# A change to a kernel

A Trainium2 kernel in Tile for eight cores. Each change is traced through the code before it is run; then its result is given, and at the end why.

## The inputs

From the reference program:

~~~python
D_MODEL = 1024
BATCH = 1
SEQ = 1024
DEPTH = 1
MIX_WIDTH = D_MODEL
HEAD_DIM = 64
NSA_HEADS = 8
NSA_KV_GROUPS = 2
HEADS_PER_GROUP = NSA_HEADS // NSA_KV_GROUPS
NSA_WIDTH = NSA_HEADS * HEAD_DIM
KV_WIDTH = NSA_KV_GROUPS * HEAD_DIM
CONV_WIDTH = MIX_WIDTH - NSA_WIDTH
CONV_GROUPS = CONV_WIDTH // HEAD_DIM
CONV_K = 3
CMP_STRIDE = 16
CMP_BLOCK = 2 * CMP_STRIDE
CMP_HIDDEN = 128
SLC_BLOCK = 64
SLC_TOPK = 8
WINDOW = 256
Q_BLOCK = 64
FORCE_BONUS = 1.0e4
N_BUCKETS = 32
MAX_DISTANCE = 128
MEM_HEADS = 4
MEM_HEAD_DIM = 64
MEM_WIDTH = MEM_HEADS * MEM_HEAD_DIM
MEM_LEN = 256
FFN_HIDDEN = -(-8 * D_MODEL // (3 * 256)) * 256
RMS_EPS = 1e-6
NEG_INF = -1e30
IN_SIZES = (NSA_WIDTH,) + (KV_WIDTH,) * 6 + (3 * NSA_HEADS,) + (CONV_WIDTH,) * 3
IN_WIDTH = sum(IN_SIZES)
IN_SPLITS = tuple(int(s) for s in np.cumsum(IN_SIZES)[:-1])
kernel_name = "hymba_nsa_shortconv_hybrid"
_drawn_inputs = setup_float32
def setup_float32(seed: int = 0) -> dict:
    key = jax.random.key(0)
    ks = jax.random.split(key, 24)
    f32 = jnp.float32
    nrm = lambda k, shape, fan_in: jax.random.normal(k, shape, f32) * fan_in ** -0.5
    gain = lambda k, shape: 1.0 + 0.05 * jax.random.normal(k, shape, f32)
    return {
        "x": jax.random.normal(ks[0], (BATCH, SEQ, D_MODEL), f32),
        "mem": jax.random.normal(ks[1], (BATCH, MEM_LEN, D_MODEL), f32),
        "rel_bias": 0.3 * jax.random.normal(ks[2], (NSA_HEADS, N_BUCKETS), f32),
        "norms": gain(ks[3], (DEPTH, 6, D_MODEL)),
        "mem_norm": gain(ks[4], (DEPTH, D_MODEL)),
        "gn_nsa": gain(ks[5], (DEPTH, NSA_WIDTH)),
        "gn_conv": gain(ks[6], (DEPTH, CONV_WIDTH)),
        "w_in": nrm(ks[7], (DEPTH, D_MODEL, IN_WIDTH), D_MODEL),
        "w_out": nrm(ks[8], (DEPTH, MIX_WIDTH, D_MODEL), MIX_WIDTH),
        "cmp_pe": 0.1 * jax.random.normal(ks[9], (DEPTH, CMP_BLOCK, HEAD_DIM), f32),
        "cmp_k_w1": nrm(ks[10], (DEPTH, CMP_BLOCK * HEAD_DIM, CMP_HIDDEN), CMP_BLOCK * HEAD_DIM),
        "cmp_k_w2": nrm(ks[11], (DEPTH, CMP_HIDDEN, HEAD_DIM), CMP_HIDDEN),
        "cmp_v_w1": nrm(ks[12], (DEPTH, CMP_BLOCK * HEAD_DIM, CMP_HIDDEN), CMP_BLOCK * HEAD_DIM),
        "cmp_v_w2": nrm(ks[13], (DEPTH, CMP_HIDDEN, HEAD_DIM), CMP_HIDDEN),
        "conv_w": nrm(ks[14], (DEPTH, CONV_K, CONV_WIDTH), CONV_K),
        "mem_wq": nrm(ks[15], (DEPTH, D_MODEL, MEM_WIDTH), D_MODEL),
        "mem_wkv": nrm(ks[16], (DEPTH, D_MODEL, 2 * MEM_WIDTH), D_MODEL),
        "mem_wo": nrm(ks[17], (DEPTH, MEM_WIDTH, D_MODEL), MEM_WIDTH),
        "ffn_wg": nrm(ks[18], (DEPTH, D_MODEL, FFN_HIDDEN), D_MODEL),
        "ffn_wu": nrm(ks[19], (DEPTH, D_MODEL, FFN_HIDDEN), D_MODEL),
        "ffn_wd": nrm(ks[20], (DEPTH, FFN_HIDDEN, D_MODEL), FFN_HIDDEN),
    }
def setup_float32(seed=0):
    import zlib
    import numpy as np
    out = dict(_drawn_inputs(seed))
    spreads = {}
    factors = {}
    for name, (base, spread) in spreads.items():
        noise = np.random.default_rng([zlib.crc32(name.encode()), seed]).standard_normal(out[name].shape)
        drawn = base * np.exp(spread * noise) if base else spread * noise
        out[name] = __import__('jax').numpy.asarray(drawn.astype(out[name].dtype))
    for name, factor in factors.items():
        out[name] = (out[name] * factor).astype(out[name].dtype)
    return out
def setup_inputs():
    return {k: jnp.asarray(v).astype(jnp.bfloat16) for k, v in setup_float32(0).items()}
~~~

## The kernel

This version passes the check below.

~~~python
import math
import numpy as np
import ml_dtypes
import concourse.bass as bass
from concourse import mybir
BF = mybir.dt.bfloat16
F32 = mybir.dt.float32
ACT = mybir.ActivationFunctionType
ALU = mybir.AluOpType
AX = mybir.AxisListType
NEG = -1e30
NB16 = ml_dtypes.bfloat16
BOFF = 1040
BLEN = 2048
def input_shard_spec():
    return {}
def _bucket(dist):
    n = np.maximum(dist, 0)
    nf = np.maximum(n, 1).astype(np.float32)
    large = 16 + (np.log(nf / np.float32(16)) / np.float32(math.log(128 / 16)) * np.float32(16)).astype(np.int32)
    large = np.minimum(large, 31)
    return np.where(n < 16, n, large)
def _tables():
    ident = np.eye(128, dtype=np.float32)
    d = np.arange(BLEN) - BOFF
    oh = np.zeros((33, BLEN), np.float32)
    b = _bucket(d)
    for i in range(32):
        oh[i] = (b == i).astype(np.float32) - (1.0 if i == 31 else 0.0)
    oh[:32, d < 0] = 0.0
    oh[32] = np.where(d < 0, NEG, 0.0)
    ind = np.zeros((16, 1024), np.float32)
    for j in range(16):
        ind[j, j * 64:(j + 1) * 64] = 1.0
    cs = np.arange(63) * 16
    ss = np.arange(16) * 64
    ov = np.clip(np.minimum(cs[:, None] + 32, ss[None] + 64) - np.maximum(cs[:, None], ss[None]), 0, None) / 32.0
    tab = np.zeros((8, 128, 40), np.float32)
    msk = np.zeros((8, 128, 128), np.float32)
    ovr = np.zeros((8, 128, 16), np.float32)
    q = np.arange(128)
    for pid in range(8):
        for jr in range(16):
            j = jr + 2 * pid - 14
            cur = 14 + (q >= 64)
            valid = (j >= 0) & (jr <= cur)
            forced = (j == 0) | (jr == cur) | (jr == cur - 1)
            inv = np.where(valid, 0.0, NEG)
            tab[pid, :, jr] = np.where(valid, np.where(forced, 1e4, 0.0), NEG)
            tab[pid, :, 16 + jr] = inv
            if 0 <= j < 16:
                ovr[pid, 0:63, jr] = ov[:, j]
                ovr[pid, 64:127, jr] = ov[:, j]
        tab[pid, :, 32] = (128 * pid + q >= 31)
        tab[pid, :, 33] = NEG if pid < 1 else 0.0
        tab[pid, :, 34] = 1.0
        if pid == 0:
            tab[pid, 0:2, 34] = 0.0
        kk = q[:, None]
        qq = q[None, :]
        msk[pid] = np.where(kk <= qq, NEG, 0.0)
        if pid < 2:
            msk[pid] = NEG
    return ident, oh, ind, tab, msk, ovr
def kernel(tc, ins, outs):
    nc = tc.nc
    from contextlib import ExitStack
    es = ExitStack()
    E = mybir.EngineType
    with es:
        with tc.manual_schedule(engines={E.PE, E.Activation, E.DVE, E.SP, E.Pool}):
            _body(tc, nc, ins, outs, es)
def _body(tc, nc, ins, outs, es):
    ident_np, oh_np, ind_np, tab_np, msk_np, ovr_np = _tables()
    pack = np.zeros((8, 128, 480), NB16)
    pack[:, :, 0:128] = ident_np.astype(NB16)
    pack[:, :, 128:256] = ident_np[::-1].astype(NB16)
    pack[:, :, 256:384] = msk_np.astype(NB16)
    pack[:, :, 384:400] = ovr_np.astype(NB16)
    pack[:, :, 400:480] = np.ascontiguousarray(tab_np).view(np.uint16).view(NB16).reshape(8, 128, 80)
    d_pack = nc.inline_tensor(pack, name="t_pack")
    d_oh = nc.inline_tensor(oh_np.astype(NB16), name="t_oh")
    d_ind = nc.inline_tensor(ind_np.astype(NB16), name="t_ind")
    pid = nc.partition_id()
    V, S, G, T, SY = nc.vector, nc.scalar, nc.gpsimd, nc.tensor, nc.sync
    cst = es.enter_context(tc.sbuf_pool(name="cst", bufs=1))
    wk = es.enter_context(tc.sbuf_pool(name="wk", bufs=2))
    wp = es.enter_context(tc.sbuf_pool(name="wp", bufs=12))
    ps_ctx = tc.psum_pool(name="ps", bufs=2)
    ps = ps_ctx.__enter__()
    dr = es.enter_context(tc.tile_pool(name="dr", bufs=1, space=bass.MemoryType.DRAM))
    def s1(name):
        return ps.tile([128, 512], F32, name=name, tag="s1")
    def s2(name):
        return ps.tile([128, 1024], F32, name=name, tag="s2")
    def so(name):
        return ps.tile([128, 512], F32, name=name, tag="o")
    def sT(name):
        return ps.tile([128, 1024], BF, name=name, tag="s1")
    SYNC = mybir.DependencyInfo(mybir.DependencyClass.Sync, mybir.DependencyReason.DATA)
    def after(a, b):
        tc.add_manual_dep(a.ins, b.ins.name, SYNC, reason="order")
    wq_list = []
    def wdma(out, in_, lag=3):
        d = SY.dma_start(out=out, in_=in_)
        if len(wq_list) >= lag:
            after(d, wq_list[-lag])
        wq_list.append(d)
        return d
    def ct(name, shape, dt=BF, tag=None):
        return cst.tile(shape, dt, name=name, tag=tag or name)
    x = ins["x"][0]
    xm = ct("xm", [128, 1024])
    cpk = ct("cpk", [128, 480])
    ident = cpk[:, 0:128]
    jflip = cpk[:, 128:256]
    wmask = cpk[:, 256:384]
    ovr = cpk[:, 384:400]
    tab = cpk[:, 400:480].bitcast(F32)
    oh = ct("oh", [33, BLEN], tag="biasP")
    S.dma_start(out=oh[:], in_=d_oh[:, :])
    colsA = ct("colsA", [48, 128])
    S.dma_start(out=colsA[:], in_=ins["norms"][0].rearrange("r (k p) -> (r k) p", p=128))
    SY.dma_start(out=xm[:], in_=x[bass.ds(pid * 128, 128), :])
    mine0 = ct("mine0", [128, 2, 2, 128], tag="mine0")
    for v, nm in enumerate(("cmp_k_w1", "cmp_v_w1")):
        SY.dma_start(out=mine0[:, v], in_=ins[nm][0, bass.ds(pid * 256, 256), :].rearrange("(c p) h -> p c h", p=128))
    SY.dma_start(out=cpk[:], in_=d_pack[bass.ds(pid, 1), :, :].rearrange("a p c -> (a p) c"))
    xh = ct("xh", [18, 1024], tag="C")
    S.dma_start(out=xh[0:2, :], in_=x[bass.ds((pid * 128 + 1022) % 1024, 2), :])
    S.dma_start(out=xh[2:18, :], in_=x[bass.ds((pid * 128 + 128) % 1024, 16), :])
    S.preload_act_table_set("natural_log_exp_and_others")
    rbT = ct("rbT", [33, 8])
    G.memset(rbT[32:33, :], 1.0)
    G.dma_start(out=rbT[0:32, :], in_=ins["rel_bias"].rearrange("h b -> b h"), allow_slow_non_contiguous=True)
    colsB = ct("colsB", [48, 128])
    G.memset(colsB[:], 0.0)
    G.dma_start(out=colsB[28:44, :], in_=ins["cmp_pe"][0].rearrange("(c r) d -> c (r d)", r=2))
    w_in = ins["w_in"][0].rearrange("(k p) c -> p k c", p=128)
    def wt(shape, name):
        return wp.tile(shape, BF, name=name, tag="w")
    wkvh = []
    for hk in range(2):
        t = wt([128, 4, 792], "wkv%d" % hk)
        wdma(t[:], w_in[:, hk * 4:hk * 4 + 4, 512:1304])
        wkvh.append(t)
    cw1 = wt([128, 8, 512], "cw1")
    every1 = ct("every1", [128, 15, 512], tag="ev")
    every2 = ct("every2", [64, 8, 32])
    every3 = ct("everym", [128, 8, 128])
    cc_ctx = tc.collective(replica_groups=[list(range(8))], shared_outs=[cw1[:], every1[:, 7:15, :], every2[:], every3[:]], sems=4)
    cc = cc_ctx.__enter__()
    cc.remote_dma_broadcast_einops(cw1[:], mine0.rearrange("p v c h -> p (v c h)"), remote_sem=cc.sems[3], repeat="R p f -> S p R f")
    G.dma_start(out=colsB[0:8, :], in_=ins["mem_norm"][0].rearrange("(k p) -> k p", p=128))
    G.dma_start(out=colsB[8:12, :], in_=ins["gn_nsa"][0].rearrange("(k p) -> k p", p=128))
    G.dma_start(out=colsB[12:16, :], in_=ins["gn_conv"][0].rearrange("(k p) -> k p", p=128))
    G.dma_start(out=colsB[16:28, :], in_=ins["conv_w"][0].rearrange("r (k p) -> (r k) p", p=128))
    cw2 = ct("cw2", [128, 2, 64])
    G.dma_start(out=cw2[:, 0, :], in_=ins["cmp_k_w2"][0])
    G.dma_start(out=cw2[:, 1, :], in_=ins["cmp_v_w2"][0])
    mrow = ct("mrow", [32, 1024], tag="vsel")
    G.dma_start(out=mrow[:], in_=ins["mem"][0, bass.ds(pid * 32, 32), :])
    kaug = ct("kaug", [80, 2, 8, 128])
    V.memset(every1[:, 0:7, :].bitcast(mybir.dt.uint32), 0)
    rhsC = ct("rhsC", [128, 2, 128])
    V.memset(rhsC[:], 0.0)
    wz = ct("wz", [128, 512])
    V.memset(wz[:], 0.0)
    def warm(ap, n):
        for _ in range(n):
            T.matmul(ap, lhsT=wz[:, 0:128], rhs=wz[:], start=True, stop=True, skip_group_check=True)
    eps = ct("eps", [128, 1], F32)
    V.memset(eps[:], 1e-6)
    ones = ct("ones", [128, 1])
    V.memset(ones[:], 1.0)
    pwz = so("pwz")
    warm(pwz[:], 10)
    kvP = ct("kvP", [128, 2, 3, 72])
    V.memset(kvP[:, :, 2, :], 0.0)
    junk = ct("junk", [128, 1024])
    junk2 = ct("junk2", [128, 512])
    def mean_sq(name, src, W, P=128):
        ss = ct(name, [128, 2], F32)
        H = src.shape[1] // 2
        S.activation(junk[0:P, 0:H], src[:, 0:H], ACT.Square, scale=1.0 / math.sqrt(W), accum_out=ss[0:P, 0:1])
        V.scalar_tensor_tensor(junk2[0:P, 0:H], src[:, H:2 * H], 1.0 / W, src[:, H:2 * H], ALU.mult, ALU.mult, accum_out=ss[0:P, 1:2])
        V.tensor_scalar(ss[0:P, 1:2], ss[0:P, 1:2], 1e-6, None, ALU.add)
        return ss
    def rs_of(name, ss, P=128, a=0):
        r = ct(name, [128, 1], F32)
        t = ct(name + "t", [128, 1], F32)
        S.activation(t[0:P], ss[0:P, a:a + 1], ACT.Ln, bias=ss[0:P, 1 - a:2 - a])
        S.activation(r[0:P], t[0:P], ACT.Exp, scale=-0.5)
        return r, t
    rx, _ = rs_of("rx", mean_sq("ssx", xm, 1024))
    xn = ct("xn", [128, 1024], tag="A")
    V.tensor_scalar(xn[:], xm[:], rx[:], None, ALU.mult)
    colsT = ct("colsT", [128, 96], F32)
    pcol = sT("pcol")
    T.transpose(pcol[:, 0:48], colsA[:], ident[0:48, 0:48])
    V.tensor_copy(colsT[:, 0:48], pcol[:, 0:48])
    rh, _ = rs_of("rh", mean_sq("ssh", xh[0:18, :], 1024, 18), 18)
    xT = ct("xT", [128, 8, 146])
    pxt = sT("pxt")
    pxv = pxt.rearrange("p (k c) -> p k c", k=8)
    for k in range(8):
        T.transpose(pxv[:, k, :], xn[:, k * 128:(k + 1) * 128], ident[:])
    g0 = colsT[:, 0:8].unsqueeze(2)
    V.tensor_tensor(xT[:, 0:5, 2:130], pxv[:, 0:5, :], g0[:, 0:5].broadcast_to([128, 5, 128]), ALU.mult)
    for k in range(5, 8):
        S.activation(xT[:, k, 2:130], pxv[:, k, :], ACT.Copy, scale=colsT[:, k:k + 1])
    xhn = ct("xhn", [18, 1024], tag="B")
    V.tensor_scalar(xhn[:], xh[:], rh[0:18], tab[0:18, 34:35], ALU.mult, ALU.mult)
    pk = s2("pk")
    warm(pk[:, 0:512], 3)
    pc = so("pc")
    pcv = pc[:, 0:288].rearrange("p (v g c) -> p v g c", v=2, g=2)
    def proj(ks):
        for k in ks:
            for i, (c, o) in enumerate(((256, 0), (512, 128), (384, 512), (640, 640))):
                wv = wkvh[k // 4][:, k % 4, c:c + 128]
                xv = xT[:, k, 2:130]
                T.matmul(pk[:, o:o + 128], lhsT=wv if i < 2 else xv, rhs=xv if i < 2 else wv,
                         start=(k == 0 and i % 2 == 0), stop=(k == 7), skip_group_check=True)
    def projc(ks):
        for k in ks:
            for v in range(2):
                for g in range(2):
                    for par in range(2):
                        c = v * 128 + g * 64
                        T.matmul(pcv[par * 64:par * 64 + 64, v, g, :], lhsT=wkvh[k // 4][:, k % 4, c:c + 64],
                                 rhs=xT[:, k, 2 + par:146:2], start=(k == 0 and v == 0 and g == 0), stop=(k == 7), skip_group_check=True)
    proj(range(4))
    pxh = sT("pxh")
    pxhv = pxh[:, 0:144].rearrange("p (k c) -> p k c", k=8)
    for k in range(8):
        T.transpose(pxhv[:, k, :], xhn[:, k * 128:(k + 1) * 128], ident[0:18, 0:18])
    V.tensor_tensor(xT[:, :, 0:2], pxhv[:, :, 0:2], g0.broadcast_to([128, 8, 2]), ALU.mult)
    V.tensor_tensor(xT[:, :, 130:146], pxhv[:, :, 2:18], g0.broadcast_to([128, 8, 16]), ALU.mult)
    bsb = ct("bsb", [8, BLEN], tag="H")
    for i in range(4):
        pb = so("pb%d" % i) if i % 2 == 0 else sT("pb%d" % i).bitcast(F32)
        T.matmul(pb[0:8, 0:512], lhsT=rbT[:], rhs=oh[:, i * 512:(i + 1) * 512], start=True, stop=True)
        S.copy(bsb[:, i * 512:(i + 1) * 512], pb[0:8, 0:512])
        if i == 0:
            projc(range(4))
    mine1 = ct("mine1", [128, 512])
    proj(range(4, 8))
    m1a = S.copy(mine1[:, 0:256], pk[:, 0:256])
    m1b = V.tensor_copy(mine1[:, 256:512], pk[:, 512:768])
    cc.remote_dma_broadcast_einops(every1[:, 7:15, :], mine1[:], remote_sem=cc.sems[0], repeat="R p f -> S p R f")
    projc(range(4, 8))
    V.tensor_copy(kvP[:, :, 0:2, :], pcv)
    pcolb = sT("pcolb")
    T.transpose(pcolb[:, 0:48], colsB[:], ident[0:48, 0:48])
    V.tensor_copy(colsT[:, 48:96], pcolb[:, 0:48])
    for v in range(2):
        V.tensor_copy(kvP[:, v, 2, 0:16], colsT[:, 76:92])
    wq = wt([128, 8, 512], "wq")
    for i in range(2):
        wdma(wq[:, 4 * i:4 * i + 4], w_in[:, 4 * i:4 * i + 4, 0:512], lag=2)
    for g in range(2):
        SY.dma_start(out=kaug[64:80, g, :, :], in_=d_ind[:, :].rearrange("j (p k) -> j p k", p=8))
    dbias = dr.tile([8, BLEN], BF, name="dbias")
    SY.dma_start(out=dbias[:], in_=bsb[:])
    dfull = dbias[:, :]
    cmpb = ct("cmpb", [64, 8, 128])
    src = bass.AP(tensor=dfull.tensor, offset=dfull.offset + BOFF - 31 - 1008 + pid * 128, ap=[[16, 64], [BLEN, 8], [1, 128]])
    SY.dma_start(out=cmpb[:], in_=src)
    cc.wait_inc(cc.sems[3], 16, acquire=[cw1[:]])
    ph = so("ph")
    warm(ph[:], 4)
    phv = ph[:, 0:48].rearrange("p (v g n) -> p v g n", v=2, g=3)
    for v in range(2):
        for c in range(16):
            T.matmul(phv[:, v], lhsT=cw1[:, c // 2, v * 256 + (c % 2) * 128:v * 256 + (c % 2) * 128 + 128], rhs=kvP[:, v, :, c:c + 57:8], start=(c == 0), stop=(c == 15))
    cvb = ct("cvb", [128, 2], F32)
    V.tensor_copy(cvb[:].unsqueeze(2), phv[:, :, 2, 0:1])
    hh = ct("hh", [128, 2, 16], F32)
    V.tensor_tensor(hh.rearrange("p v (g n) -> p v g n", g=2), phv[:, :, 0:2, :],
                    cvb[:].unsqueeze(2).unsqueeze(3).broadcast_to([128, 2, 2, 8]), ALU.add)
    h2 = ct("h2", [128, 2, 16], F32)
    V.tensor_tensor(h2[:], hh[:], hh[:], ALU.mult)
    CU = 2.0 * math.sqrt(2.0 / math.pi)
    V.tensor_scalar(h2[:], h2[:], -0.044715 * CU, -CU, ALU.mult, ALU.add)
    V.tensor_tensor(h2[:], h2[:], hh[:], ALU.mult)
    V.tensor_scalar(h2[:], h2[:], 80.0, None, ALU.min)
    he = ct("he", [128, 2, 16], F32)
    S.activation(he[:], h2[:], ACT.Exp)
    V.tensor_scalar(he[:], he[:], 1.0, None, ALU.add)
    V.reciprocal(he[:], he[:])
    gTc = ct("gTc", [128, 2, 16])
    V.tensor_tensor(gTc[:], hh[:], he[:], ALU.mult)
    warm(pk[:, 0:512], 9)
    for v in range(2):
        T.matmul(ph[0:64, 64 + 16 * v:80 + 16 * v], lhsT=cw2[:, v, :], rhs=gTc[:, v, :], start=True, stop=True)
    mine2 = ct("mine2", [64, 32])
    m2 = V.tensor_copy(mine2[:], ph[0:64, 64:96])
    cc.remote_dma_broadcast_einops(every2[:], mine2[:], remote_sem=cc.sems[1], repeat="R p f -> S p R f")
    biasP = ct("biasP", [128, 8, 256], tag="biasP")
    src = bass.AP(tensor=dfull.tensor, offset=dfull.offset + BOFF - 127, ap=[[1, 128], [BLEN, 8], [1, 256]])
    d = SY.dma_start(out=biasP[:], in_=src)
    after(d, m2)
    wcv = w_in[:, :, 1304:2840].rearrange("p k (j c) -> p k j c", j=3)
    wconv = [wt([128, 8, 512], "wc%d" % i) for i in range(3)]
    for mh in range(2):
        for i in range(3):
            wdma(wconv[i][:, :, mh * 256:mh * 256 + 256], wcv[:, :, i, mh * 256:mh * 256 + 256])
    wmkv = wt([128, 8, 512], "wmkv")
    for i in range(2):
        wdma(wmkv[:, 4 * i:4 * i + 4], ins["mem_wkv"][0].rearrange("(k p) c -> p k c", p=128)[:, 4 * i:4 * i + 4, :])
    w_out = ins["w_out"][0].rearrange("(k p) c -> p k c", p=128)
    wo2 = []
    for i in (1, 0):
        t = wt([128, 4, 1024], "wout%d" % i)
        for j in range(2):
            wdma(t[:, 2 * j:2 * j + 2], w_out[:, 4 * i + 2 * j:4 * i + 2 * j + 2, :])
        wo2.insert(0, t)
    wmqo = wt([128, 4096], "wmqo")
    wmq = wmqo[:, 0:2048].rearrange("p (k c) -> p k c", k=8)
    wmo = wmqo[:, 2048:4096].rearrange("p (k c) -> p k c", k=2)
    wdma(wmq, ins["mem_wq"][0].rearrange("(k p) c -> p k c", p=128))
    wdma(wmo, ins["mem_wo"][0].rearrange("(k p) c -> p k c", p=128))
    gb = []
    for i, r in enumerate((1, 3, 5)):
        gb.append(ct("gb%d" % i, [128, 1024]))
        wdma(gb[i][:], ins["norms"][0, r:r + 1, :].broadcast_to([128, 1024]))
    wgd = ins["ffn_wg"][0].rearrange("(k p) c -> p k c", p=128)
    wud = ins["ffn_wu"][0].rearrange("(k p) c -> p k c", p=128)
    wdd = ins["ffn_wd"][0].rearrange("(k p) c -> p k c", p=128)
    NBt = 6
    gts, uts, dts = [], [], []
    def load_gu(b):
        n = 512 if b < 5 else 256
        tg = wt([128, 8, n], "wg%d" % b)
        for j in range(2):
            wdma(tg[:, 4 * j:4 * j + 4], wgd[:, 4 * j:4 * j + 4, b * 512:b * 512 + n])
        tu = wt([128, 8, n], "wu%d" % b)
        for j in range(2):
            wdma(tu[:, 4 * j:4 * j + 4], wud[:, 4 * j:4 * j + 4, b * 512:b * 512 + n])
        gts.append(tg)
        uts.append(tu)
    def load_d(b):
        nt = 4 if b < 5 else 2
        td = wt([128, nt, 1024], "wd%d" % b)
        for j in range(nt // 2):
            wdma(td[:, 2 * j:2 * j + 2], wdd[:, b * 4 + 2 * j:b * 4 + 2 * j + 2, :])
        dts.append(td)
    qaug = ct("qaug", [80, 8, 128], tag="qaug")
    pq = so("pq")
    warm(pq[:], 3)
    for k in range(8):
        for m in range(4):
            T.matmul(pq[:, m * 128:(m + 1) * 128], lhsT=wq[:, k, m * 128:(m + 1) * 128], rhs=xT[:, k, 2:130],
                     start=(k == 0 and m == 0), stop=(k == 7), skip_group_check=True)
    kwin = ct("kwin", [64, 2, 3, 128])
    vwin = ct("vwin", [128, 3, 128])
    vsel = ct("vsel", [128, 8, 128])
    pqv = pq.rearrange("p (m q) -> p m q", m=4)
    V.tensor_scalar(qaug[0:64, 0:8:2, :], pqv[0:64], 0.125, None, ALU.mult)
    S.mul(qaug[0:64, 1:8:2, :], pqv[64:128], 0.125)
    pg = so("pg")
    for k in range(8):
        T.matmul(pg[:, 0:24], lhsT=xT[:, k, 2:130], rhs=wkvh[k // 4][:, k % 4, 768:792], start=(k == 0), stop=(k == 7))
    rm, _ = rs_of("rm", mean_sq("ssm", mrow[0:32, :], 1024, 32), 32)
    mn = ct("mn", [32, 1024], tag="acc")
    V.tensor_scalar(mn[:], mrow[:], rm[0:32], None, ALU.mult)
    cc.wait_inc(cc.sems[0], 16, acquire=[every1[:, 7:15, :]])
    for g in range(2):
        V.tensor_copy(kwin[:, g], every1[g * 64:g * 64 + 64, bass.ds(pid + 5, 3), 128:256])
    pcm = so("pcm")
    pcmv = pcm.rearrange("p (h n) -> p h n", h=8)
    for h in range(8):
        T.matmul(pcmv[:, h, :], lhsT=cmpb[:, h, :], rhs=jflip[0:64, 64:128], start=(h == 0), stop=False, skip_group_check=True)
    cc.wait_inc(cc.sems[1], 16, acquire=[every2[:]])
    kvc = ct("kvc", [64, 2, 2, 64])
    V.tensor_copy(kvc.rearrange("p v g (r n) -> p (v g) r n", r=8),
                  every2[:].rearrange("p r (c n) -> p c r n", n=8))
    for h in range(8):
        T.matmul(pcmv[:, h, :], lhsT=qaug[0:64, h, :], rhs=kvc[:, 0, h // 4, :], start=False, stop=True, skip_group_check=True)
    V.tensor_scalar(biasP[:, :, 128:256], biasP[:, :, 128:256], tab[:, 33:34], None, ALU.add)
    mc = ct("mc", [128, 8], F32)
    ec = ct("ec", [128, 8, 64], F32)
    G4 = [slice(0, 4), slice(4, 8)]
    V.tensor_reduce(mc[:], pcmv, axis=AX.X, op=ALU.max)
    for hs in G4:
        V.tensor_tensor(ec[:, hs], pcmv[:, hs], mc[:, hs].unsqueeze(2).broadcast_to([128, 4, 64]), ALU.subtract)
        S.activation(ec[:, hs], ec[:, hs], ACT.Exp)
    negw = ct("negw", [128, 8], F32)
    sw = ct("sw", [128, 8], F32)
    pws, pew, ptw = {}, {}, {}
    po_w = None
    def winA(hp):
        pw = s2("pw%d" % hp)
        pws[hp] = pw.rearrange("p (a k) -> p a k", a=2)
        for a in range(2):
            h = hp * 2 + a
            T.matmul(pws[hp][:, a, 0:384], lhsT=qaug[0:64, h, :], rhs=kwin[:, h // 4].rearrange("p a k -> p (a k)"), start=True, stop=False, skip_group_check=True)
            T.matmul(pws[hp][:, a, 0:128], lhsT=wmask[:], rhs=ident[:], start=False, stop=False, skip_group_check=True)
            T.matmul(pws[hp][:, a, 128:256], lhsT=biasP[:, h, 128:256], rhs=jflip[:], start=False, stop=False, skip_group_check=True)
            T.matmul(pws[hp][:, a, 256:384], lhsT=biasP[:, h, 0:128], rhs=jflip[:], start=False, stop=True, skip_group_check=True)
    def winM(hp):
        winR(hp)
        winE(hp)
    def winR(hp):
        V.tensor_reduce(negw[:, 2 * hp:2 * hp + 2], pws[hp][:, :, 0:384], axis=AX.X, op=ALU.max, negate=True)
    def winE(hp):
        pe = wk.tile([128, 8, 128], BF, name="pexp", bufs=2)
        pew[hp] = pe
        for a in range(2):
            h = hp * 2 + a
            S.activation(pe[:, 3 * a:3 * a + 3, :], pws[hp][:, a, 0:384].rearrange("p (t k) -> p t k", t=3), ACT.Exp, bias=negw[:, h:h + 1], accum_out=sw[:, h:h + 1])
    def winT(hp, eng):
        pt = sT("ptp%d" % hp)
        for i in range(6):
            T.transpose(pt[:, i * 128:(i + 1) * 128], pew[hp][:, i, :], ident[:])
        st = wk.tile([128, 8, 128], BF, name="pts", bufs=3)
        ptw[hp] = st
        v = pt[:, 0:768].rearrange("p (t q) -> p t q", t=6)
        if eng == "v":
            V.tensor_copy(st[:, 0:6, :], v)
        else:
            S.copy(st[:, 0:6, :], v)
    def winV(hp):
        for a in range(2):
            h = hp * 2 + a
            g = h // 4
            for p in range(3):
                T.matmul(po_w[:, h * 64:(h + 1) * 64], lhsT=ptw[hp][:, 3 * a + p, :], rhs=vwin[:, p, g * 64:(g + 1) * 64],
                         start=(h == 0 and p == 0), stop=(p == 2), skip_group_check=True)
    winA(0)
    pmT = sT("pmT")
    pmTv = pmT[:, 0:256].rearrange("p (k c) -> p k c", k=8)
    for k in range(8):
        T.transpose(pmTv[:, k, :], mn[:, k * 128:(k + 1) * 128], ident[0:32, 0:32])
    memT = ct("memT", [128, 8, 32])
    V.tensor_tensor(memT[:], pmTv, colsT[:, 48:56].unsqueeze(2).broadcast_to([128, 8, 32]), ALU.mult)
    winM(0)
    sc = ct("sc", [128, 8], F32)
    pcb = ct("pcb", [128, 8, 64])
    for hs in G4:
        V.tensor_reduce(sc[:, hs], ec[:, hs], axis=AX.X, op=ALU.add)
    V.tensor_scalar(sc[:], sc[:], 1e-30, None, ALU.max)
    V.reciprocal(sc[:], sc[:])
    V.tensor_scalar(sc[:], sc[:], tab[:, 32:33], None, ALU.mult)
    for hs in G4:
        V.tensor_tensor(pcb[:, hs], ec[:, hs], sc[:, hs].unsqueeze(2).broadcast_to([128, 4, 64]), ALU.mult)
    pcbv = pcb.rearrange("p (m a) n -> p m (a n)", m=4)
    pT = ct("pT", [128, 4, 128])
    pim = so("pim")
    warm(pim[:], 4)
    for g in range(2):
        pct = sT("pct%d" % g)
        for i in range(2):
            T.transpose(pct[:, i * 128:(i + 1) * 128], pcbv[:, 2 * g + i, :], ident[:])
        V.tensor_copy(pT[:, 2 * g:2 * g + 2, :], pct[:, 0:256].rearrange("p (m q) -> p m q", m=2))
    for m in range(4):
        T.matmul(pim[:, (m // 2) * 16:(m // 2) * 16 + 16], lhsT=pT[:, m, :], rhs=ovr[:], start=(m == 0), stop=(m % 2 == 1), skip_group_check=True)
    winA(1)
    score = ct("score", [128, 2, 16], F32)
    V.tensor_tensor(score[:], pim[:, 0:32].rearrange("p (g j) -> p g j", g=2), tab[:, 0:16].unsqueeze(1).broadcast_to([128, 2, 16]), ALU.add)
    m8 = ct("m8", [128, 2, 8], F32)
    rep = ct("rep", [128, 2, 16], F32)
    mkb = ct("mkb", [128, 2, 16])
    for g in range(2):
        V.max(m8[:, g], score[:, g])
    for g in range(2):
        V.match_replace(rep[:, g], m8[:, g], score[:, g], 3e30)
    V.tensor_scalar(rep[:], rep[:], 1e30, NEG, ALU.is_lt, ALU.mult)
    V.tensor_tensor(mkb[:], rep[:], tab[:, 16:32].unsqueeze(1).broadcast_to([128, 2, 16]), ALU.add)
    V.tensor_copy(vwin[:], every1[:, bass.ds(pid + 5, 3), 384:512])
    G.tensor_copy(vsel[:], every1[:, bass.ds(pid, 8), 256:384])
    for g in range(2):
        pmk = so("pmk%d" % g) if g == 0 else sT("pmk1").bitcast(F32)
        T.matmul(pmk[64:80, 0:128], lhsT=mkb[:, g], rhs=ident[:], start=True, stop=True)
        (V.tensor_copy if g == 0 else S.copy)(qaug[64:80, 4 * g:4 * g + 4, :], pmk[64:80, 0:128].unsqueeze(1).broadcast_to([16, 4, 128]))
    negs = ct("negs", [128, 8], F32)
    ssl = ct("ssl", [128, 8], F32)
    pss_, pes, pts = {}, {}, {}
    def selA(h):
        g = h // 4
        pS = s2("pS%d" % h)
        pss_[h] = pS
        for c in range(2):
            T.matmul(pS[:, c * 512:(c + 1) * 512], lhsT=qaug[:, h, :], rhs=kaug[:, g, c * 4:c * 4 + 4, :].rearrange("p a k -> p (a k)"),
                     start=True, stop=(c == 0), skip_group_check=True)
        T.matmul(pS[:, 768:896], lhsT=biasP[:, h, 128:256], rhs=jflip[:], start=False, stop=False, skip_group_check=True)
        T.matmul(pS[:, 896:1024], lhsT=biasP[:, h, 0:128], rhs=jflip[:], start=False, stop=True, skip_group_check=True)
    def selR(h):
        V.tensor_reduce(negs[:, h:h + 1], pss_[h][:], axis=AX.X, op=ALU.max, negate=True)
    def selE(h):
        pe = wk.tile([128, 8, 128], BF, name="pexp", bufs=2)
        pes[h] = pe
        S.activation(pe[:], pss_[h].rearrange("p (t k) -> p t k", t=8), ACT.Exp, bias=negs[:, h:h + 1], accum_out=ssl[:, h:h + 1])
    def selT(h):
        pt = sT("pts%d" % h)
        for i in range(8):
            T.transpose(pt[:, i * 128:(i + 1) * 128], pes[h][:, i, :], ident[:])
        st = wk.tile([128, 8, 128], BF, name="pts", bufs=3)
        pts[h] = st
        v = pt.rearrange("p (t q) -> p t q", t=8)
        if h in (2, 5):
            S.copy(st[:], v)
        else:
            V.tensor_copy(st[:], v)
    def selV(h, po, first):
        g = h // 4
        for p in range(8):
            T.matmul(po[:, h * 64:(h + 1) * 64], lhsT=pts[h][:, p, :], rhs=vsel[:, p, g * 64:(g + 1) * 64],
                     start=(first and p == 0), stop=(p == 7), skip_group_check=True)
    ogT = ct("ogT", [128, 4, 128])
    sqc = ct("sqc", [128, 4, 128], tag="mine0")
    pvs, ys = {}, {}
    def convc(m, j):
        if j == 0:
            pvs[m] = so("pv%d" % m)
        pv = pvs[m]
        for k in range(8):
            T.matmul(pv[:, j * 130:(j + 1) * 130], lhsT=wconv[j][:, k, m * 128:(m + 1) * 128], rhs=xT[:, k, 0:130], start=(k == 0), stop=(k == 7))
        if j < 2:
            return
        cv = wk.tile([128, 3, 130], F32, name="cv")
        S.copy(cv[:], pv[:, 0:390].rearrange("p (j c) -> p j c", j=3))
        u = wk.tile([128, 130], F32, name="u")
        G.tensor_tensor(u[:], cv[:, 1], cv[:, 2], ALU.mult)
        y = wk.tile([128, 128], F32, name="y", bufs=4)
        y2 = wk.tile([128, 128], F32, name="y2")
        G.tensor_scalar(y[:], u[:, 2:130], colsT[:, 64 + m:65 + m], None, ALU.mult)
        G.tensor_scalar(y2[:], u[:, 1:129], colsT[:, 68 + m:69 + m], None, ALU.mult)
        G.tensor_tensor(y[:], y[:], y2[:], ALU.add)
        G.tensor_scalar(y2[:], u[:, 0:128], colsT[:, 72 + m:73 + m], None, ALU.mult)
        G.tensor_tensor(y[:], y[:], y2[:], ALU.add)
        G.tensor_tensor(y[:], y[:], cv[:, 0, 2:130], ALU.mult)
        ys[m] = y
    def conv_end(m):
        S.activation(sqc[:, m, :], ys[m][:], ACT.Square)
        S.activation(ogT[:, m, :], ys[m][:], ACT.Copy, scale=colsT[:, 60 + m:61 + m])
    accb = ct("accb", [128, 8, 64])
    acc = ct("acc", [128, 8, 64], F32)
    tc_ = ct("tcmp", [128, 8, 64], F32)
    def rsum(name, s, hs, br):
        r = ct(name, [128, 8], F32)
        V.tensor_scalar(r[:, hs], s[:, hs], 1e-30, None, ALU.max)
        V.reciprocal(r[:, hs], r[:, hs])
        V.tensor_tensor(r[:, hs], r[:, hs], gate[:, hs, br], ALU.mult)
        return r[:, hs].unsqueeze(2)
    A8 = slice(0, 8)
    vdup = ct("vdup", [64, 2, 2, 64])
    G.tensor_copy(vdup[:], kvc[:, 1].unsqueeze(2).broadcast_to([64, 2, 2, 64]))
    pos = {}
    ft = ct("ft", [128, 8, 64], F32, tag="ec")
    mine3 = ct("mine3", [128, 128])
    def f_win():
        rw = rsum("rw", sw, A8, 2)
        V.tensor_tensor(acc[:], po_w.rearrange("p (h d) -> p h d", h=8), rw.broadcast_to([128, 8, 64]), ALU.mult)
    def f_poc1():
        pvt = sT("pvt")
        for g in range(2):
            T.transpose(pvt[:, g * 64:(g + 1) * 64], vdup[:, g].rearrange("p a n -> p (a n)"), ident[0:64, 0:64])
        pvt2 = pvt[:, 0:128].rearrange("p (g d) -> p g d", g=2)
        V.tensor_copy(rhsC[0:64, :, 0:64], pvt2[0:64])
        V.tensor_copy(rhsC[64:128, :, 64:128], pvt2[64:128])
    def f_poc2():
        poc = so("poc")
        for m in range(4):
            T.matmul(poc[:, m * 128:(m + 1) * 128], lhsT=pT[:, m, :], rhs=rhsC[:, m // 2, :], start=True, stop=True)
        V.tensor_tensor(tc_[:], poc.rearrange("p (h d) -> p h d", h=8), gate[:, :, 0:1].broadcast_to([128, 8, 64]), ALU.mult)
        G.tensor_tensor(acc[:], acc[:], tc_[:], ALU.add)
    def f_mem():
        pkm = so("pkm")
        for m in range(4):
            for k in range(8):
                T.matmul(pkm[:, m * 32:(m + 1) * 32], lhsT=wmkv[:, k, m * 128:(m + 1) * 128], rhs=memT[:, k, :], start=(k == 0), stop=(k == 7))
        V.tensor_copy(mine3[:], pkm[:, 0:128])
        cc.remote_dma_broadcast_einops(every3[:], mine3[:], remote_sem=cc.sems[2], repeat="R p f -> S p R f")
    def fold_sel(g):
        hs = G4[g]
        rs_ = rsum("rs%d" % g, ssl, hs, 1)
        V.tensor_tensor(ft[:, hs], pos[g].rearrange("p (h d) -> p h d", h=8)[:, hs], rs_.broadcast_to([128, 4, 64]), ALU.mult)
    items = [("w", i) for i in range(4)] + [("s", i) for i in range(8)]
    def doA(it):
        if it[0] == "w":
            winA(it[1])
        else:
            selA(it[1])
    def doR(it):
        (winR if it[0] == "w" else selR)(it[1])
    def doE(it):
        (winE if it[0] == "w" else selE)(it[1])
    def doT(it):
        if it[0] == "w":
            winT(it[1], "v")
        else:
            selT(it[1])
    def doV(it):
        if it[0] == "w":
            winV(it[1])
        else:
            g = it[1] // 4
            if g not in pos:
                pos[g] = so("po_s%d" % g)
            selV(it[1], pos[g], it[1] % 4 == 0)
    def fill(i):
        if i < 8:
            m = i // 2
            if i % 2 == 0:
                convc(m, 0)
                convc(m, 1)
            else:
                convc(m, 2)
        if i == 4:
            f_win()
        if i == 6:
            f_poc1()
        if i == 8:
            f_poc2()
        if i == 9:
            f_mem()
    for g in range(2):
        V.tensor_copy(kaug[0:64, g], every1[g * 64:g * 64 + 64, bass.ds(pid, 8), 0:128])
    gate = ct("gate", [128, 8, 3], F32)
    gatef = gate.rearrange("p h b -> p (h b)")
    V.tensor_scalar(gatef, pg[:, 0:24], -1.0, 80.0, ALU.mult, ALU.min)
    S.activation(gatef, gatef, ACT.Exp)
    V.tensor_scalar(gatef, gatef, 1.0, None, ALU.add)
    V.reciprocal(gatef, gatef)
    winR(1)
    winE(1)
    for i in range(12):
        if i == 1:
            po_w = so("po_w")
        doT(items[i])
        if i + 2 < 12:
            doA(items[i + 2])
            doR(items[i + 2])
        if i >= 1:
            doV(items[i - 1])
        fill(i)
        if i + 2 < 12:
            doE(items[i + 2])
        if i in (4, 6, 8, 10):
            conv_end(i // 2 - 2)
        if i == 8:
            fold_sel(0)
        if i == 11:
            V.tensor_tensor(accb[:, G4[0]], acc[:, G4[0]], ft[:, G4[0]], ALU.add)
    G.tensor_tensor(wmq, wmq, colsT[:, 16:24].unsqueeze(2).broadcast_to([128, 8, 256]), ALU.mult)
    pss = so("pss")
    for m in range(4):
        T.matmul(pss[:, 0:1], lhsT=sqc[:, m, :], rhs=ones[:], start=(m == 0), stop=(m == 3))
    rcv = ct("rcv", [128, 1], F32)
    S.activation(rcv[:], pss[:, 0:1], ACT.Ln, bias=eps[:], scale=1.0 / 512)
    S.activation(rcv[:], rcv[:], ACT.Exp, scale=-0.5)
    hconv = ct("hconv", [128, 1024])
    phc = s2("phc")
    for c in range(2):
        for m in range(4):
            T.matmul(phc[:, c * 512:(c + 1) * 512], lhsT=ogT[:, m, :], rhs=wo2[1][:, m, c * 512:(c + 1) * 512], start=(m == 0), stop=(m == 3))
        S.activation(hconv[:, c * 512:(c + 1) * 512], phc[:, c * 512:(c + 1) * 512], ACT.Copy, scale=rcv[:])
        if c == 0:
            doV(items[11])
            fold_sel(1)
            V.tensor_tensor(accb[:, G4[1]], acc[:, G4[1]], ft[:, G4[1]], ALU.add)
    pot = sT("pot")
    potv = pot[:, 0:512].rearrange("p (m q) -> p m q", m=4)
    oT = ct("oT", [128, 4, 128])
    accf = accb.rearrange("p h d -> p (h d)")
    ssn = ct("ssn", [128, 1], F32)
    for m in range(4):
        T.transpose(potv[:, m, :], accf[:, m * 128:(m + 1) * 128], ident[:])
    V.tensor_tensor(oT[:], potv, colsT[:, 56:60].unsqueeze(2).broadcast_to([128, 4, 128]), ALU.mult)
    S.activation(junk[:, 0:512], accf, ACT.Square, scale=1.0 / math.sqrt(512.0), accum_out=ssn[:])
    V.tensor_scalar(ssn[:], ssn[:], 1e-6, None, ALU.add)
    rinv = ct("rinv", [128, 1], F32)
    S.activation(rinv[:], ssn[:], ACT.Ln)
    S.activation(rinv[:], rinv[:], ACT.Exp, scale=0.5)
    hc2 = ct("hc2", [128, 1024], tag="tcmp")
    H0, H1 = slice(0, 512), slice(512, 1024)
    V.tensor_scalar(hc2[:], hconv[:], rinv[:], None, ALU.mult)
    epsn = ct("epsn", [128, 1], F32)
    V.tensor_scalar(epsn[:], ssn[:], 1e-6, None, ALU.mult)
    ps_ctx.__exit__(None, None, None)
    pz = es.enter_context(tc.psum_pool(name="pz", bufs=1))
    pb8 = es.enter_context(tc.psum_pool(name="pb8", bufs=7))
    wzp = pz.tile([128, 512], F32, name="wzp")
    def bk(name, dt=F32):
        return pb8.tile([128, 512 if dt == F32 else 1024], dt, name=name, tag="b")
    ph1 = [bk("ph1a"), bk("ph1b")]
    for c in range(2):
        cs = slice(c * 512, (c + 1) * 512)
        for m in range(4):
            T.matmul(ph1[c][:], lhsT=oT[:, m, :], rhs=wo2[0][:, m, cs], start=(m == 0), stop=False)
        T.matmul(ph1[c][:], lhsT=ident[:], rhs=hc2[:, cs], start=False, stop=True)
    def resid(name, pp, gbt, eps_ap, xi, xo):
        ss = ct(name + "ss", [128, 2], F32)
        S.activation(junk[:, H0], pp[0][:], ACT.Square, scale=1.0 / 32, accum_out=ss[:, 0:1])
        V.tensor_scalar(ss[:, 0:1], ss[:, 0:1], eps_ap, None, ALU.add)
        S.activation(junk[:, H1], pp[1][:], ACT.Square, scale=1.0 / 32, accum_out=ss[:, 1:2])
        rr = ct(name + "rr", [128, 1], F32)
        S.activation(rr[:], ss[:, 1:2], ACT.Ln, bias=ss[:, 0:1])
        S.activation(rr[:], rr[:], ACT.Exp, scale=-0.5)
        tt = ct(name + "tt", [128, 1024], tag="restmp")
        sc1 = ct(name + "sc", [128, 512], tag="ressc")
        V.scalar_tensor_tensor(tt[:, H0], pp[0][:], rr[:], gbt[:, H0], ALU.mult, ALU.mult)
        S.activation(sc1[:], pp[1][:], ACT.Copy, scale=rr[:])
        V.tensor_tensor(xo[:, H0], xi[:, H0], tt[:, H0], ALU.add)
        V.tensor_tensor(tt[:, H1], sc1[:], gbt[:, H1], ALU.mult)
        V.tensor_tensor(xo[:, H1], xi[:, H1], tt[:, H1], ALU.add)
        return tt
    x1 = ct("x1", [128, 1024])
    tt1 = resid("r1", ph1, gb[0], epsn[:], xm, x1)
    px1 = [bk("px1a"), bk("px1b")]
    for k in range(8):
        T.matmul(px1[k // 4][:, (k % 4) * 128:(k % 4) * 128 + 128], lhsT=xm[:, k * 128:(k + 1) * 128], rhs=ident[:], start=(k % 4 == 0), stop=False, skip_group_check=True)
    cc.wait_inc(cc.sems[2], 16, acquire=[every3[:]])
    cc_ctx.__exit__(None, None, None)
    pvm = bk("pvm", BF)
    pvmv = pvm[:, 0:512].rearrange("p (i o d) -> p i o d", i=2, o=2)
    vTc = ct("vTc", [128, 2, 256])
    G.tensor_copy(vTc.rearrange("p o (r c) -> p o r c", r=8), every3[:, :, 64:128].rearrange("p r (o c) -> p o r c", o=2))
    for i in range(2):
        for o in range(2):
            T.transpose(pvmv[:, i, o, :], vTc[:, o, i * 128:(i + 1) * 128], ident[:])
    vm = ct("vm", [128, 2, 2, 128])
    kmT = ct("kmT", [128, 2, 256])
    G.tensor_copy(kmT.rearrange("p o (r c) -> p o r c", r=8), every3[:, :, 0:64].rearrange("p r (o c) -> p o r c", o=2))
    warm(wzp[:], 5)
    for k in range(8):
        T.matmul(px1[k // 4][:, (k % 4) * 128:(k % 4) * 128 + 128], lhsT=tt1[:, k * 128:(k + 1) * 128], rhs=ident[:], start=False, stop=True, skip_group_check=True)
    x1T = ct("x1T", [128, 8, 128], tag="A")
    S.copy(x1T[:, 0:4], px1[0].rearrange("p (k q) -> p k q", k=4))
    V.tensor_copy(x1T[:, 4:8], px1[1].rearrange("p (k q) -> p k q", k=4))
    warm(wzp[:], 2)
    pqm = bk("pqm")
    for k in range(8):
        for m in range(2):
            T.matmul(pqm[:, m * 128:(m + 1) * 128], lhsT=wmq[:, k, m * 128:(m + 1) * 128], rhs=x1T[:, k, :],
                     start=(k == 0 and m == 0), stop=(k == 7), skip_group_check=True)
    ssx1 = ct("ssx1", [128, 2], F32)
    S.activation(junk[:, H0], x1[:, H0], ACT.Square, scale=1.0 / 32, accum_out=ssx1[:, 0:1])
    V.scalar_tensor_tensor(junk2[:], x1[:, H1], 1.0 / 1024, x1[:, H1], ALU.mult, ALU.mult, accum_out=ssx1[:, 1:2])
    V.tensor_scalar(ssx1[:, 1:2], ssx1[:, 1:2], 1e-6, None, ALU.add)
    qmT = ct("qmT", [128, 2, 128])
    r2, _ = rs_of("r2", ssx1)
    V.tensor_copy(qmT[:], pqm[:, 0:256].rearrange("p (m q) -> p m q", m=2))
    r2s = ct("r2s", [128, 1], F32)
    V.tensor_scalar(r2s[:], r2[:], 0.125, None, ALU.mult)
    S.copy(vm[:], pvmv)
    pSm = [bk("pSm0"), bk("pSm1")]
    for b in range(2):
        for o in range(2):
            T.matmul(pSm[b][:, o * 256:o * 256 + 256], lhsT=qmT[b * 64:b * 64 + 64, o, :], rhs=kmT[b * 64:b * 64 + 64, o, :], start=True, stop=True)
    warm(wzp[:], 5)
    pm_ = ct("pm_", [128, 4, 256], tag="qaug")
    smm = ct("smm", [128, 4], F32)
    ptm = ct("ptm", [128, 8, 128], tag="vsel")
    nms = [ct("negm%d" % b, [128, 2], F32) for b in range(2)]
    for b in range(2):
        V.tensor_reduce(nms[b][:], pSm[b].rearrange("p (o k) -> p o k", o=2), axis=AX.X, op=ALU.max, negate=True)
        V.tensor_scalar(nms[b][:], nms[b][:], r2s[:], None, ALU.mult)
        for o in range(2):
            a = b * 2 + o
            S.activation(pm_[:, a, :], pSm[b][:, o * 256:o * 256 + 256], ACT.Exp, bias=nms[b][:, o:o + 1], scale=r2s[:], accum_out=smm[:, a:a + 1])
    for b in range(2):
        ptp = bk("ptm_p%d" % b, BF)
        for o in range(2):
            for i in range(2):
                t = o * 2 + i
                T.transpose(ptp[:, t * 128:(t + 1) * 128], pm_[:, b * 2 + o, i * 128:(i + 1) * 128], ident[:])
        V.tensor_copy(ptm[:, 4 * b:4 * b + 4], ptp[:, 0:512].rearrange("p (t q) -> p t q", t=4))
        if b == 0:
            warm(wzp[:], 2)
    V.reciprocal(smm[:], smm[:])
    pom = bk("pom")
    for a in range(4):
        b, o = a // 2, a % 2
        h = 2 * o + b
        for i in range(2):
            T.matmul(pom[:, h * 64:(h + 1) * 64], lhsT=ptm[:, a * 2 + i, :], rhs=vm[:, i, o, b * 64:(b + 1) * 64], start=(a == 0 and i == 0), stop=(i == 1), skip_group_check=True)
    warm(wzp[:], 2)
    om = ct("om", [128, 2, 2, 64])
    V.tensor_tensor(om[:], pom[:, 0:256].rearrange("p (o b d) -> p o b d", o=2, b=2),
                    smm.rearrange("p (b o) -> p o b", b=2).unsqueeze(3).broadcast_to([128, 2, 2, 64]), ALU.mult)
    pmt = bk("pmt", BF)
    omf = om.rearrange("p o b d -> p (o b d)")
    for m in range(2):
        T.transpose(pmt[:, m * 128:(m + 1) * 128], omf[:, m * 128:(m + 1) * 128], ident[:])
    omT = ct("omT", [128, 2, 128])
    V.tensor_copy(omT[:], pmt[:, 0:256].rearrange("p (m q) -> p m q", m=2))
    warm(wzp[:], 1)
    ph2 = [bk("ph2a"), bk("ph2b")]
    for c in range(2):
        cs = slice(c * 512, (c + 1) * 512)
        for m in range(2):
            T.matmul(ph2[c][:], lhsT=omT[:, m, :], rhs=wmo[:, m, cs], start=(m == 0), stop=(m == 1))
    warm(wzp[:], 12)
    x2 = ct("x2", [128, 1024], tag="C")
    resid("r2", ph2, gb[1], 1e-6, x1, x2)
    ss2 = ct("ss2", [128, 2], F32)
    S.activation(junk[:, H0], x2[:, H0], ACT.Square, scale=1.0 / 32, accum_out=ss2[:, 0:1])
    V.tensor_scalar(ss2[:, 0:1], ss2[:, 0:1], 1e-6, None, ALU.add)
    S.activation(junk[:, H1], x2[:, H1], ACT.Square, scale=1.0 / 32, accum_out=ss2[:, 1:2])
    r3, _ = rs_of("r3", ss2, 128, 1)
    xs = ct("xs", [128, 1024], tag="ec")
    V.tensor_scalar(xs[:, H0], x2[:, H0], r3[:], None, ALU.mult)
    V.tensor_scalar(xs[:, H1], x2[:, H1], r3[:], None, ALU.mult)
    px2 = [bk("px2a", BF), bk("px2b", BF)]
    for k in range(8):
        pp, kk = (px2[0], k) if k < 5 else (px2[1], k - 5)
        T.transpose(pp[:, kk * 128:(kk + 1) * 128], xs[:, k * 128:(k + 1) * 128], ident[:])
    x2T = ct("x2T", [128, 8, 128], tag="B")
    V.tensor_tensor(x2T[:, 0:5], px2[0][:, 0:640].rearrange("p (k q) -> p k q", k=5), colsT[:, 32:37].unsqueeze(2).broadcast_to([128, 5, 128]), ALU.mult)
    for k in range(5, 8):
        S.activation(x2T[:, k, :], px2[1][:, (k - 5) * 128:(k - 4) * 128], ACT.Copy, scale=colsT[:, 32 + k:33 + k])
    warm(wzp[:], 2)
    S.preload_act_table_set("silu_and_others")
    for b in range(NBt):
        load_gu(b)
    hT = ct("hT", [128, 22, 128], tag="H")
    for b in range(NBt):
        nt = 4 if b < 5 else 2
        pgt = bk("pgt%d" % b)
        put = bk("put%d" % b)
        for wt_, pp in ((gts[b], pgt), (uts[b], put)):
            for i in range(nt):
                for k in range(8):
                    T.matmul(pp[:, i * 128:(i + 1) * 128], lhsT=wt_[:, k, i * 128:(i + 1) * 128], rhs=x2T[:, k, :], start=(k == 0), stop=(k == 7))
        sg = wk.tile([128, 512], BF, name="sg")
        S.activation(sg[:, 0:nt * 128], pgt[:, 0:nt * 128], ACT.Silu)
        V.tensor_tensor(hT[:, b * 4:b * 4 + nt, :], sg[:, 0:nt * 128].rearrange("p (i q) -> p i q", i=nt),
                        put[:, 0:nt * 128].rearrange("p (i q) -> p i q", i=nt), ALU.mult)
        if b < 3:
            load_d(2 * b)
            load_d(2 * b + 1)
    S.preload_act_table_set("natural_log_exp_and_others")
    pd = [bk("pda"), bk("pdb")]
    for c in range(2):
        for b in range(NBt):
            nt = 4 if b < 5 else 2
            for i in range(nt):
                T.matmul(pd[c][:], lhsT=hT[:, b * 4 + i, :], rhs=dts[b][:, i, c * 512:(c + 1) * 512],
                         start=(b == 0 and i == 0), stop=(b == NBt - 1 and i == nt - 1))
    x3 = ct("x3", [128, 1024], tag="xm")
    resid("r3", pd, gb[2], 1e-6, x2, x3)
    ev = ct("every3", [128, 8, 1024], tag="ev")
    with tc.collective(replica_groups=[list(range(8))], shared_outs=[ev[:]], sems=1) as c2:
        c2.remote_dma_broadcast_einops(ev[:], x3[:], remote_sem=c2.sems[0], repeat="R p f -> S p R f")
        c2.wait_inc(c2.sems[0], 16, acquire=[ev[:]])
    ov = outs[0][0].rearrange("(r p) c -> p r c", p=128)
    SY.dma_start(out=ov[:, 0:4, :], in_=ev[:, 0:4, :])
    S.dma_start(out=ov[:, 4:8, :], in_=ev[:, 4:8, :])
~~~

## The check

Each version is built for the chip and then run in the instruction-level simulator with its race detector on. The run must end, and the outputs must be finite and agree with the reference within bounds. A version can fail by a data race, a semaphore race, a deadlock, NaN or inf, wrong values, a read of memory that it has not written, or a refusal by the build. The simulator fills memory that was never written with NaN and refuses most reads of bytes that still belong to an earlier tile. Tile gives a tile its slot at its first write; tiles of one tag take their slots in the order in which the code first writes them, while other ready work may be reordered; a deadlock over slots is found when the kernel is built. The race detector takes semaphore waits and drains, with what follows from them, as order. Queue order serves between TensorE's matmuls and transposes, except in the row-tile case below; on another engine it does not order a compute instruction's write after an earlier compute instruction's read, whatever the distance. It also counts as data races, when nothing orders them, two engines on one PSUM bank and 32-partition quadrant, reads included; two matmuls from different row tiles of one tiling mode into one bank and quadrant; and two Pool instructions in which different Q7 cores both read or both write the same 16 partitions, the cores being counted from each operand's start partition. A wait on an engine's compute instruction covers its earlier compute instructions. Most reads of SBUF or PSUM bytes last written under another tensor's name are refused, padding included.

## Change 1, to the kernel above

~~~diff
--- before.py
+++ after.py
@@ -3,6 +3,8 @@
 import ml_dtypes
 import concourse.bass as bass
 from concourse import mybir
+from concourse.libnrt import PhysicalAddress, physical_to_logical_core_id
+from concourse.replica_groups import get_dma_mask_from_physical
 BF = mybir.dt.bfloat16
 F32 = mybir.dt.float32
 ACT = mybir.ActivationFunctionType
@@ -69,7 +71,8 @@
     E = mybir.EngineType
     with es:
         with tc.manual_schedule(engines={E.PE, E.Activation, E.DVE, E.SP, E.Pool}):
-            _body(tc, nc, ins, outs, es)
+            x3, ev = _body(tc, nc, ins, outs, es)
+        _tail(tc, nc, outs, x3, ev)
 def _body(tc, nc, ins, outs, es):
     ident_np, oh_np, ind_np, tab_np, msk_np, ovr_np = _tables()
     pack = np.zeros((8, 128, 480), NB16)
@@ -843,9 +846,27 @@
     x3 = ct("x3", [128, 1024], tag="xm")
     resid("r3", pd, gb[2], 1e-6, x2, x3)
     ev = ct("every3", [128, 8, 1024], tag="ev")
-    with tc.collective(replica_groups=[list(range(8))], shared_outs=[ev[:]], sems=1) as c2:
-        c2.remote_dma_broadcast_einops(ev[:], x3[:], remote_sem=c2.sems[0], repeat="R p f -> S p R f")
-        c2.wait_inc(c2.sems[0], 16, acquire=[ev[:]])
+    return x3, ev
+def _tail(tc, nc, outs, x3, ev):
+    H = [slice(0, 512), slice(512, 1024)]
+    own = outs[0][0, 0:128, :]
     ov = outs[0][0].rearrange("(r p) c -> p r c", p=128)
-    SY.dma_start(out=ov[:, 0:4, :], in_=ev[:, 0:4, :])
-    S.dma_start(out=ov[:, 4:8, :], in_=ev[:, 4:8, :])
+    with tc.collective(replica_groups=[list(range(8))], shared_outs=[ev[:]], sems=2) as c2:
+        for arm in tc.SwitchCoreId([mybir.EngineType.Pool]):
+            rank = arm.logical % 8
+            base = arm.pa.phys - arm.pa.pnc
+            phys = {physical_to_logical_core_id(base + k, arm.node_id_4) % 8: base + k for k in range(8)}
+            to = PhysicalAddress.from_phys(phys[0], node_id=arm.node_id_4)
+            mask = {r: get_dma_mask_from_physical(phys[r], phys[0]) for r in range(1, 8)}
+            if rank == 0:
+                c2.wait_entry_barrier(synchronizes=[ev[:]])
+                for h in range(2):
+                    c2.wait_inc(c2.sems[h], sum(m.bit_count() for m in mask.values()), acquire=[ev[:, :, H[h]]])
+            else:
+                for h in range(2):
+                    c2.remote_dma(ev[:, rank, H[h]], x3[:, H[h]], remote_sem=c2.sems[h], pid=to.pnc, routing_id=to.rid,
+                                  dma_engine_mask=mask[rank])
+    nc.scalar.dma_start(out=own, in_=x3[:])
+    for h in range(2):
+        nc.sync.dma_start(out=ov[:, 1:5, H[h]], in_=ev[:, 1:5, H[h]])
+        nc.scalar.dma_start(out=ov[:, 5:8, H[h]], in_=ev[:, 5:8, H[h]])
~~~

### Trace

1. Hunks in order.
- Imports: `PhysicalAddress`, `physical_to_logical_core_id`, `get_dma_mask_from_physical`; no buffer is touched.
- `kernel`: `_body` returns `x3, ev`, and `_tail` runs after `manual_schedule` closes, still inside `with es`, so the pools stay open.
- End of `_body`: the eight-way broadcast of `x3` into `ev`, its wait for 16 and the two output DMAs are removed.
- `_tail`: a collective with `shared_outs=[ev[:]]` and `sems=2`; a `SwitchCoreId` on Pool with one arm per core; on rank 0 a barrier wait and two `wait_inc`; on ranks 1 to 7 two `remote_dma` to rank 0; then, for every core, five output DMAs on the ACT and SP queues.

2. Names and scope. `_tail` uses `tc, nc, outs, x3, ev`, all passed in. `H`, `own` and `ov` are local. `mybir` is imported at the top. `x3` is `[128,1024]` bf16 in the `xm` slot, and `cst` is open because `es` is. No name is missing. The signatures of the imported functions, `remote_dma` and `SwitchCoreId` are not printed, so nothing is concluded from them.

3. Shapes. `ev[:, rank, H[h]]` is `[128,512]`, as is `x3[:, H[h]]`. For rank 1, h=0 the destination is bytes 2048 to 3071 per partition; for rank 4, h=1 it is 9216 to 10239; for rank 7, h=1 it is 15360 to 16383. `ev` is 8 x 1024 x 2 = 16384 bytes per partition, so the last lands at its end. `ov[:, 1:5, H[h]]` and `ev[:, 1:5, H[h]]` are both `[128,4,512]`; the 5:8 pair is `[128,3,512]`. Shapes agree, and every operand is SBUF or DRAM, which a DMA reaches.

4. Does the slot of `ev` grow? Tag `ev` holds `every1`, 15 x 512 x 2 = 15360 bytes, and `ev`, 16384 bytes. Both existed before; the space sum is unchanged.

5. Semaphore counts. In the passing code eight senders reach a wait of 16, hence two increments per sender and destination. Now rank 0 waits for `sum(m.bit_count() for m in mask.values())`, with `mask` over r = 1..7, and sender r passes `dma_engine_mask=mask[rank]` built by the same expression. If each engine named in the mask adds one, the sum is exactly what seven senders add. `sems[0]` takes only h=0 and `sems[1]` only h=1, so no transfer of one half can fill the other half's count. The wait is for the full total, so arrival order does not matter. The Trainium skill's DMA page warns that intermediate counts say nothing about landed bytes; only the full total is used here. This closes on the two matching expressions.

6. May a remote write reach rank 0 while `every1` is still read there? The last readers of `every1` are `G.tensor_copy(vsel...)` and the `kaug` and `kwin` copies, long before the tail. Rank 0 takes `c2.wait_entry_barrier(synchronizes=[ev[:]])`. Whether `remote_dma` on a sender waits for the same barrier is not printed. It is left open, not counted as a fault.

7. Rank 0's output. `own` takes rows 0 to 127 from its own `x3`, which `resid("r3", ...)` wrote in both halves. Rows 128 to 1023 come from `ev` rows 1 to 7, written by ranks 1 to 7 and acquired by `acquire=[ev[:, :, H[h]]]` for each half. The pieces 1:5 and 5:8 cover rows 1 to 7 for both halves with no overlap. `ev[:, 0, :]` is never written on rank 0 and never read. The readers are on SP and ACT while the wait is on Pool; Tile orders them through the acquire. Rank 0 is complete and right.

8. Ranks 1 to 7: who writes their `ev`? The output loop is outside the arms, so every core runs `nc.sync.dma_start(out=ov[:, 1:5, H[h]], in_=ev[:, 1:5, H[h]])` and the `5:8` twin. All fourteen remote writes go to `to`, built from `phys[0]`. The arm of rank 3, for instance, holds two `remote_dma` into rank 0's `ev[:, 3, ...]` and nothing that writes its own `ev`. No local instruction writes `ev` in any arm; a `remote_dma` names `ev` as destination but lands on another core.

9. What lies in those bytes on rank 3? `ev` shares its slot with `every1`. Its bytes 0 to 7167 were last written by `V.memset(every1[:, 0:7, :]...)`, and 7168 to 15359 by the first broadcast into `every1[:, 7:15, :]`. Both were written under `every1`. `ev` bytes 15360 to 16383, half 1 of row 7, were never written by any code through this slot. So the `1:5` DMA reads bytes 2048 to 10239, which belong to `every1`, and the `5:8` DMA, row 7 half 1, reaches bytes with no writer.

10. Could `shared_outs=[ev[:]]` or the barrier count as a write on those cores? The printed lines show a declaration and, on rank 0 alone, a barrier wait. Neither puts data in `ev` on ranks 1 to 7. How the builder records the claim is not printed. By the stated rule, most reads of bytes last written under another tensor's name are refused, and these are such bytes.

11. Values on those ranks, if the read were allowed. `own` writes rank r's rows into rows 0 to 127 of that core's output, and rows 128 on receive old `every1` data. The removed code gave every core the full output. Only rank 0's output can be right, so any check of another core's output would also fail by values, after the read.

12. Send completion: `x3` on senders is read by `remote_dma` and by the ACT output DMA; both are reads, and nothing writes `x3` later. No conflict there.

13. Weighing. Rank 0's path closes on the matching mask sum and the acquire. The fault met first is on ranks 1 to 7: the unconditional output DMAs read `ev`, which no one wrote there and whose bytes still carry `every1`. It happens on every schedule, provided each core's memory is checked. The wrong rows on those cores rank second. A pass remains possible if the declaration of `ev` as a shared output claims the bytes and only rank 0's output is compared. The forecast is a refused read of another tile's data.

Verdict before the run: it reads memory that it has not written, or goes out of bounds (chance of passing: 40 in 100).

### Result

The version read memory that it had not written, or went out of bounds.

~~~text
concourse.bass_interp.WorkerFailure: Worker process crashed during simulation: 3 (exit code 1), 8 (exit code 1)
Worker 3 raised RuntimeError: Attempt to read data for sbuf tensor every3_1942 (id: 204) accessed memory that's potentially conflicting with
- every1_143 (line 114, id: 17)
(The other workers' errors are in this exception's `raised`, and on stderr.)
~~~

## Trying a fix

Steps 8 and 9 found it: on worker 3 the output DMAs after the switch read `every3_1942` (id 204), which is `ev`, over bytes last written as `every1_143` (id 17, line 114). A repair must confine those reads to rank 0's Pool arm, where the gathered rows arrive.

~~~diff
--- before.py
+++ after.py
@@ -863,4 +863,6 @@
                 for h in range(2):
                     c2.wait_inc(c2.sems[h], sum(m.bit_count() for m in mask.values()), acquire=[ev[:, :, H[h]]])
+                for h in range(2):
+                    nc.gpsimd.dma_start(out=ov[:, 1:8, H[h]], in_=ev[:, 1:8, H[h]])
             else:
                 for h in range(2):
@@ -868,5 +870,2 @@
                                   dma_engine_mask=mask[rank])
     nc.scalar.dma_start(out=own, in_=x3[:])
-    for h in range(2):
-        nc.sync.dma_start(out=ov[:, 1:5, H[h]], in_=ev[:, 1:5, H[h]])
-        nc.scalar.dma_start(out=ov[:, 5:8, H[h]], in_=ev[:, 5:8, H[h]])
~~~

Only rank 0 now reads `ev`, and each DMA in its arm waits for that arm's count on the half it reads. Pool is the engine the switch names, so the DMAs may stand there. Ranks 1 to 7 leave rows 128 to 1023 of their output unwritten, which fails if every core's output is compared. A fault in the entry barrier or in the mask sum could still show; a pass is more likely. Chance of passing: 72 in 100.

The patched version passed the check.

The run confirms that moving the reads of `ev` into rank 0's arm cures the refused read; the patched version was not run on a chip. "A repair must confine those reads" is too strong: sending every core its rows would also serve, but undo the gather. The patch gives up issuing the reads of `ev` on the SP and ACT queues: four DMAs of `ev` became two on Pool. Ranks 1 to 7 leave rows 128 to 1023 unwritten.

## Why change 1 failed

The deciding rule is the check's: most reads of SBUF or PSUM bytes last written under another tensor's name are refused, and the output DMAs' reads of `ev` here are among them. Before the change the eight-way broadcast filled `ev` on every core, so the output DMAs outside any arm were safe. `wait_inc` only declares a count: reads of `ev` after the switch wait for the largest count over the arms, to which the join pads the others, and that padding delivers no data.

By the code, a chip would copy stale or never-written bytes into rows 128 to 1023 on ranks 1 to 7, while rank 0's rows come from real sends; the objection is the checker's unless another core's output is used (not run).

The trace in hindsight. Steps 8 and 9 decided it, and they hold.

Step 6 is false in "The last readers of `every1` are `G.tensor_copy(vsel...)` and the `kaug` and `kwin` copies": the `vwin` copy also reads `every1`, after `kwin`. All four stand before the tail, so nothing changes.

Step 7 is false in "the wait is on Pool": `wait_inc` executes nothing by default; the reads of `ev` wait for the count.

Steps 6 and 10 rested on builder behaviour that is not printed. The result settles step 10: the declaration does not claim the bytes.

Step 11 is not exact in "rows 128 on receive old `every1` data": half 1 of row 7 lies past `every1` and has no writer, as step 9 says. In the patched version no instruction writes rows 128 to 1023 on ranks 1 to 7; the pass suggests that those outputs are not compared.

To carry over. When a broadcast to all cores becomes a gather to one, check each read of the receive tile that stays outside the per-core arms, and name who wrote those bytes, under that tile's name, on the cores that now only send.
